# RWKV scan: interleaved order of the two directions' score jobs, all XV products moved ahead of CT, and the norm-out and bonus steps moved after the inverse levels

A Trainium2 kernel in raw Bass, reviewed for correctness before it was run.

## The reference

~~~python
import math
import jax, jax.numpy as jnp
from jax import lax
import numpy as np
D_MODEL = 1024
BATCH = 1
SEQ = 128
DEPTH = 2
DEC_BATCH = 1
DEC_SEQ = 512
PAST_LEN = 128
GRID_W = 64
N_MIXERS = 2
N_A_LAYERS = (DEPTH + 1) // 2
N_B_LAYERS = DEPTH // 2
EXPAND = 2
D_INNER = EXPAND * D_MODEL
HYENA_ORDER = 2
FILTER_EMB = 33
FILTER_BANDS = (FILTER_EMB - 1) // 2
FILTER_HIDDEN = 64
DECAY_TARGET = 1e-2
FAST_DECAY_PCT = 0.3
SLOW_DECAY_PCT = 1.5
MIN_DECAY = math.log(DECAY_TARGET) / SLOW_DECAY_PCT
MAX_DECAY = math.log(DECAY_TARGET) / FAST_DECAY_PCT
HEAD_SIZE = 64
N_HEADS = D_INNER // HEAD_SIZE
DECAY_LORA = 64
ICLR_LORA = 64
N_SHIFT_MIX = 6
NORM_EPS = 1e-6
GN_EPS = 64e-5
kernel_name = "hyena_rwkv7_prefix_diffusion_step"
def _rms_norm(x, g):
    xf = x.astype(jnp.float32)
    y = xf * lax.rsqrt(jnp.mean(xf * xf, axis=-1, keepdims=True) + NORM_EPS)
    return (y * g.astype(jnp.float32)).astype(x.dtype)
def _adaln(cond, w, b):
    m = jax.nn.silu(cond) @ w + b
    shift, scale, gate = jnp.split(m, 3, axis=-1)
    return shift[:, None, :], scale[:, None, :], gate[:, None, :]
def _short_conv(u, w, b):
    up = jnp.pad(u, ((0, 0), (1, 1), (0, 0)))
    return up[:, :-2] * w[0] + up[:, 1:-1] * w[1] + up[:, 2:] * w[2] + b
def _hyena_filter_spectrum(L, w1, b1, w2, b2, w3, b3, freq, w4):
    f32 = jnp.float32
    t = jnp.linspace(0.0, 1.0, L, dtype=f32)[:, None]
    pos = jnp.arange(L, dtype=f32)[:, None]
    bands = jnp.linspace(1e-4, FILTER_BANDS - 1, FILTER_BANDS, dtype=f32)[None, :]
    ang = (2.0 * math.pi / L) * pos * bands
    feats = jnp.concatenate([t, jnp.cos(ang), -jnp.sin(ang)], axis=-1)
    fr = freq.astype(f32)
    hid = jnp.sin(fr * (feats @ w1.astype(f32) + b1.astype(f32)))
    hid = jnp.sin(fr * (hid @ w2.astype(f32) + b2.astype(f32)))
    hid = jnp.sin(fr * (hid @ w3.astype(f32) + b3.astype(f32)))
    h = (hid @ w4.astype(f32)).reshape(L, 2, HYENA_ORDER, D_INNER)
    deltas = jnp.abs(jnp.linspace(MIN_DECAY, MAX_DECAY, D_INNER, dtype=f32))
    h = h * jnp.exp(-t[:, :, None, None] * deltas)
    h_f, h_b = h[:, 0], h[:, 1]
    taps = jnp.concatenate([h_f, jnp.zeros_like(h_f[:1]), h_b[:0:-1]], axis=0)
    return jnp.fft.rfft(taps, axis=0)
def _long_conv(u, spec, bias):
    L = u.shape[1]
    n = 2 * L
    U = jnp.fft.rfft(u, n=n, axis=1)
    y = jnp.fft.irfft(U * spec[None], n=n, axis=1)[:, :L]
    return y + u * bias
def _hyena_mixer(h, P, j):
    f32 = jnp.float32
    L = h.shape[1]
    E = D_INNER
    proj = h @ P["hy_w_in"][j] + P["hy_b_in"][j]
    vx, zg = proj[..., : 3 * E], proj[..., 3 * E:]
    vx = _short_conv(vx, P["hy_conv_w"][j], P["hy_conv_b"][j])
    v, x1, x2 = jnp.split(vx, 3, axis=-1)
    spec = _hyena_filter_spectrum(L, P["hy_f_w1"][j], P["hy_f_b1"][j], P["hy_f_w2"][j], P["hy_f_b2"][j],
                                  P["hy_f_w3"][j], P["hy_f_b3"][j], P["hy_f_freq"][j], P["hy_f_w4"][j])
    fft_bias = P["hy_fft_bias"][j].astype(f32)
    y = v.astype(f32)
    for o, gate in enumerate((x1, x2)):
        y = gate.astype(f32) * _long_conv(y, spec[:, o], fft_bias[o])
    y = y.astype(h.dtype) * jax.nn.silu(zg)
    return y @ P["hy_w_out"][j] + P["hy_b_out"][j]
def _shift_context(x):
    half = x.shape[-1] // 2
    prev = jnp.pad(x[:, :-1, :half], ((0, 0), (1, 0), (0, 0)))
    nxt = jnp.pad(x[:, 1:, half:], ((0, 0), (0, 1), (0, 0)))
    return jnp.concatenate([prev, nxt], axis=-1)
def _shift_grid(x):
    B, L, D = x.shape
    rows = L // GRID_W
    q = D // 4
    g = x.reshape(B, rows, GRID_W, D)
    left = jnp.pad(g[:, :, :-1, :q], ((0, 0), (0, 0), (1, 0), (0, 0)))
    right = jnp.pad(g[:, :, 1:, q:2 * q], ((0, 0), (0, 0), (0, 1), (0, 0)))
    up = jnp.pad(g[:, :-1, :, 2 * q:3 * q], ((0, 0), (1, 0), (0, 0), (0, 0)))
    down = jnp.pad(g[:, 1:, :, 3 * q:], ((0, 0), (0, 1), (0, 0), (0, 0)))
    return jnp.concatenate([left, right, up, down], axis=-1).reshape(B, L, D)
def _wkv7_scan(r, w, k, v, a, b, s0, reverse):
    def step(S, inp):
        r_t, w_t, k_t, v_t, a_t, b_t = inp
        sa = jnp.einsum("bhvk,bhk->bhv", S, a_t)
        S = S * w_t[:, :, None, :] + sa[..., :, None] * b_t[..., None, :] + v_t[..., :, None] * k_t[..., None, :]
        return S, jnp.einsum("bhvk,bhk->bhv", S, r_t)
    xs = tuple(jnp.moveaxis(t, 1, 0) for t in (r, w, k, v, a, b))
    s_fin, ys = lax.scan(step, s0.astype(jnp.float32), xs, reverse=reverse)
    return jnp.moveaxis(ys, 0, 1), s_fin
def _rwkv_mixer(h, h_shift, s0_f, s0_b, P, j):
    f32 = jnp.float32
    B, L, _ = h.shape
    xx = h_shift - h
    mu = P["rw_mu"][j]
    xr, xw, xk, xv, xa, xg = (h + xx * mu[m] for m in range(N_SHIFT_MIX))
    r = (xr @ P["rw_w_r"][j]).astype(f32)
    k = (xk @ P["rw_w_k"][j]).astype(f32)
    v = (xv @ P["rw_w_v"][j]).astype(f32)
    zg = xg @ P["rw_w_z"][j]
    w_lo = jnp.tanh(jnp.einsum("bld,zdr->zblr", xw, P["rw_w1"][j]))
    w_raw = (P["rw_w0"][j][:, None, None, :] + jnp.einsum("zblr,zre->zble", w_lo, P["rw_w2"][j])).astype(f32)
    decay = jnp.exp(-jnp.exp(-jax.nn.softplus(-w_raw) - 0.5))
    a_lo = jnp.einsum("bld,zdr->zblr", xa, P["rw_a1"][j])
    iclr = jax.nn.sigmoid((P["rw_a0"][j][:, None, None, :]
                           + jnp.einsum("zblr,zre->zble", a_lo, P["rw_a2"][j])).astype(f32))
    k_k = P["rw_k_k"][j].astype(f32)
    k_a = P["rw_k_a"][j].astype(f32)
    heads = lambda t: t.reshape(t.shape[:-1] + (N_HEADS, HEAD_SIZE))
    kk = heads(k * k_k)
    kk = kk / jnp.maximum(jnp.sqrt(jnp.sum(kk * kk, axis=-1, keepdims=True)), 1e-12)
    k_dir = heads(k[None] * (1.0 + (iclr - 1.0) * k_a))
    r_h, v_h = heads(r), heads(v)
    decay_h, iclr_h = heads(decay), heads(iclr)
    o_f, s_f = _wkv7_scan(r_h, decay_h[0], k_dir[0], v_h, -kk, kk * iclr_h[0], s0_f, False)
    o_b, s_b = _wkv7_scan(r_h, decay_h[1], k_dir[1], v_h, -kk, kk * iclr_h[1], s0_b, True)
    o = o_f + o_b
    mean = jnp.mean(o, axis=-1, keepdims=True)
    var = jnp.mean(jnp.square(o - mean), axis=-1, keepdims=True)
    o = (o - mean) * lax.rsqrt(var + GN_EPS)
    bonus = jnp.einsum("blhn,zblhn,zhn->blh", r_h, k_dir, P["rw_r_k"][j].astype(f32))[..., None] * v_h
    o = (o.reshape(B, L, D_INNER) * P["rw_gn_w"][j].astype(f32) + P["rw_gn_b"][j].astype(f32)
         + bonus.reshape(B, L, D_INNER))
    out = (o.astype(h.dtype) * jax.nn.silu(zg)) @ P["rw_w_o"][j]
    return out, s_f, s_b
def _trunk(x, cond, shift_fn, init_fwd, init_bwd, P):
    B = x.shape[0]
    fin_f, fin_b = [], []
    for i in range(DEPTH):
        shift, scale, gate = _adaln(cond, P["ada_w"][i], P["ada_b"][i])
        h = _rms_norm(x, P["norm_pre"][i]) * (1.0 + scale) + shift
        j = i // N_MIXERS
        if i % N_MIXERS == 0:
            out = _hyena_mixer(h, P, j)
        else:
            if init_fwd is None:
                s0_f = jnp.zeros((B, N_HEADS, HEAD_SIZE, HEAD_SIZE), jnp.float32)
                s0_b = jnp.zeros((B, N_HEADS, HEAD_SIZE, HEAD_SIZE), jnp.float32)
            else:
                s0_f, s0_b = init_fwd[:, j], init_bwd[:, j]
            out, s_f, s_b = _rwkv_mixer(h, shift_fn(h), s0_f, s0_b, P, j)
            fin_f.append(s_f)
            fin_b.append(s_b)
        x = x + gate * _rms_norm(out, P["norm_post"][i])
    return x, fin_f, fin_b
def setup_inputs(seed: int = 0) -> dict:
    key = jax.random.key(seed)
    ks = iter(jax.random.split(key, 64))
    f32 = jnp.float32
    nrm = lambda shape, s: jax.random.normal(next(ks), shape, f32) * s
    uni = lambda shape, lo, hi: jax.random.uniform(next(ks), shape, f32, lo, hi)
    D, E, H, N = D_MODEL, D_INNER, N_HEADS, HEAD_SIZE
    NA, NB, FH = N_A_LAYERS, N_B_LAYERS, FILTER_HIDDEN
    inp = {}
    inp["x_prompt"] = nrm((BATCH, SEQ, D), 1.0)
    inp["x_sample"] = nrm((DEC_BATCH, DEC_SEQ, D), 1.0)
    inp["state_rwkv_fwd"] = nrm((DEC_BATCH, NB, H, N, N), 0.3)
    inp["state_rwkv_bwd"] = nrm((DEC_BATCH, NB, H, N, N), 0.3)
    inp["c"] = nrm((DEC_BATCH, D), 1.0)
    inp["c_ctx"] = nrm((D,), 1.0)
    inp["ada_w"] = nrm((DEPTH, D, 3 * D), D ** -0.5)
    inp["ada_b"] = nrm((DEPTH, 3 * D), 0.02)
    inp["norm_pre"] = 1.0 + nrm((DEPTH, D), 0.05)
    inp["norm_post"] = 1.0 + nrm((DEPTH, D), 0.05)
    inp["hy_w_in"] = nrm((NA, D, 4 * E), D ** -0.5)
    inp["hy_b_in"] = nrm((NA, 4 * E), 0.02)
    inp["hy_conv_w"] = nrm((NA, 3, 3 * E), 3 ** -0.5)
    inp["hy_conv_b"] = nrm((NA, 3 * E), 0.02)
    inp["hy_f_w1"] = nrm((NA, FILTER_EMB, FH), FILTER_EMB ** -0.5)
    inp["hy_f_b1"] = nrm((NA, FH), 0.1)
    inp["hy_f_w2"] = nrm((NA, FH, FH), FH ** -0.5)
    inp["hy_f_b2"] = nrm((NA, FH), 0.1)
    inp["hy_f_w3"] = nrm((NA, FH, FH), FH ** -0.5)
    inp["hy_f_b3"] = nrm((NA, FH), 0.1)
    inp["hy_f_freq"] = 1.0 + nrm((NA, FH), 0.1)
    inp["hy_f_w4"] = nrm((NA, FH, 2 * HYENA_ORDER * E), FH ** -0.5)
    inp["hy_fft_bias"] = nrm((NA, HYENA_ORDER, E), 0.5)
    inp["hy_w_out"] = nrm((NA, E, D), E ** -0.5)
    inp["hy_b_out"] = nrm((NA, D), 0.02)
    inp["rw_mu"] = uni((NB, N_SHIFT_MIX, D), 0.0, 1.0)
    inp["rw_w_r"] = nrm((NB, D, E), D ** -0.5)
    inp["rw_w_k"] = nrm((NB, D, E), D ** -0.5)
    inp["rw_w_v"] = nrm((NB, D, E), D ** -0.5)
    inp["rw_w_z"] = nrm((NB, D, E), D ** -0.5)
    inp["rw_w0"] = uni((NB, 2, E), -4.0, 0.0)
    inp["rw_w1"] = nrm((NB, 2, D, DECAY_LORA), D ** -0.5)
    inp["rw_w2"] = nrm((NB, 2, DECAY_LORA, E), 0.1 * DECAY_LORA ** -0.5)
    inp["rw_a0"] = nrm((NB, 2, E), 0.5)
    inp["rw_a1"] = nrm((NB, 2, D, ICLR_LORA), D ** -0.5)
    inp["rw_a2"] = nrm((NB, 2, ICLR_LORA, E), 0.5 * ICLR_LORA ** -0.5)
    inp["rw_k_k"] = 0.85 + nrm((NB, E), 0.05)
    inp["rw_k_a"] = 1.0 + nrm((NB, E), 0.05)
    inp["rw_r_k"] = nrm((NB, 2, H, N), 0.1)
    inp["rw_gn_w"] = 1.0 + nrm((NB, E), 0.05)
    inp["rw_gn_b"] = nrm((NB, E), 0.02)
    inp["rw_w_o"] = nrm((NB, E, D), E ** -0.5)
    return inp
def reference(x_prompt, x_sample, state_rwkv_fwd, state_rwkv_bwd, c, c_ctx, ada_w, ada_b, norm_pre, norm_post,
              hy_w_in, hy_b_in, hy_conv_w, hy_conv_b, hy_f_w1, hy_f_b1, hy_f_w2, hy_f_b2, hy_f_w3, hy_f_b3,
              hy_f_freq, hy_f_w4, hy_fft_bias, hy_w_out, hy_b_out, rw_mu, rw_w_r, rw_w_k, rw_w_v, rw_w_z,
              rw_w0, rw_w1, rw_w2, rw_a0, rw_a1, rw_a2, rw_k_k, rw_k_a, rw_r_k, rw_gn_w, rw_gn_b, rw_w_o):
    P = dict(ada_w=ada_w, ada_b=ada_b, norm_pre=norm_pre, norm_post=norm_post,
             hy_w_in=hy_w_in, hy_b_in=hy_b_in, hy_conv_w=hy_conv_w, hy_conv_b=hy_conv_b,
             hy_f_w1=hy_f_w1, hy_f_b1=hy_f_b1, hy_f_w2=hy_f_w2, hy_f_b2=hy_f_b2, hy_f_w3=hy_f_w3, hy_f_b3=hy_f_b3,
             hy_f_freq=hy_f_freq, hy_f_w4=hy_f_w4, hy_fft_bias=hy_fft_bias, hy_w_out=hy_w_out, hy_b_out=hy_b_out,
             rw_mu=rw_mu, rw_w_r=rw_w_r, rw_w_k=rw_w_k, rw_w_v=rw_w_v, rw_w_z=rw_w_z,
             rw_w0=rw_w0, rw_w1=rw_w1, rw_w2=rw_w2, rw_a0=rw_a0, rw_a1=rw_a1, rw_a2=rw_a2,
             rw_k_k=rw_k_k, rw_k_a=rw_k_a, rw_r_k=rw_r_k, rw_gn_w=rw_gn_w, rw_gn_b=rw_gn_b, rw_w_o=rw_w_o)
    y_prompt, fin_f, fin_b = _trunk(x_prompt, c_ctx[None, :], _shift_context, None, None, P)
    new_state_fwd = jnp.stack(fin_f, axis=1)
    new_state_bwd = jnp.stack(fin_b, axis=1)
    y_sample, _, _ = _trunk(x_sample, c, _shift_grid, state_rwkv_fwd, state_rwkv_bwd, P)
    return (y_prompt, y_sample, new_state_fwd, new_state_bwd)
_drawn_inputs = setup_inputs
def setup_inputs(seed=0):
    import zlib
    import numpy as np
    out = dict(_drawn_inputs(seed))
    spreads = {}
    factors = {'state_rwkv_fwd': 7.039,
     'state_rwkv_bwd': 7.774,
     'hy_b_out': 24.547,
     'rw_w1': 2.896,
     'rw_w2': 3.219,
     'rw_gn_w': 3.01,
     'rw_gn_b': 7.614}
    for name, (base, spread) in spreads.items():
        noise = np.random.default_rng([zlib.crc32(name.encode()), seed]).standard_normal(out[name].shape)
        drawn = base * np.exp(spread * noise) if base else spread * noise
        out[name] = __import__('jax').numpy.asarray(drawn.astype(out[name].dtype))
    for name, factor in factors.items():
        out[name] = (out[name] * factor).astype(out[name].dtype)
    return out
~~~

## The kernel before

This version passed the check below.

Parts that the change does not touch are left out, as marked.

~~~python
import concourse.bass as bass
from concourse import mybir
from contextlib import ExitStack
import numpy as np
F32 = mybir.dt.float32
ALU = mybir.AluOpType
ACT = mybir.ActivationFunctionType
MUL, ADD, SUB = ALU.mult, ALU.add, ALU.subtract
P = 128
D = 1024
E = 2048
LS, LP = 512, 128
T = LS + LP
NT = T // P
KD = D // P
KE = E // P
GRID = 64
ROWS = LS // GRID
HID = 64
EMB = 33
C = 64
NC = T // C
CS = LS // C
LEVELS = 6
CB = 512
NB = E // CB
EPS = 1e-6
GN_EPS = 64e-5
DECAY_MAX = float(np.exp(-0.5))
TAB = {}
# ... lines 31 to 35 left out
TAB_N = _at
DFT = {}
# ... lines 38 to 41 left out
DFT_N = _at
class Steps:
    def __init__(self, nc, stack, name, marks, by=1):
        self.sem = stack.enter_context(nc.semaphore(name))
# ... lines 46 to 84 left out
def modulation(nc, A, G, M):
    mm, stt, ts, tt, act = make_ops(nc)
    ps, tab, col = G["ps"], G["tab"], G["col"]
    with ExitStack() as st:
        sb = lambda n, s: st.enter_context(nc.sbuf_tensor(n, s, F32))
# ... lines 90 to 92 left out
        RING = 3
# ... lines 94 to 97 left out
        s_small = st.enter_context(nc.semaphore("mod_vectors_loaded"))
        s_tab = st.enter_context(nc.semaphore("mod_tables_loaded"))
        s_aw = [st.enter_context(nc.semaphore(f"mod_weights_{k}")) for k in range(RING)]
        s_out = st.enter_context(nc.semaphore("mod_gate_stored"))
# ... lines 102 to 204 left out
def load_norm(nc, A, G, M, l, hT):
    mm, stt, ts, tt, act = make_ops(nc)
    ps, tab = G["ps"], G["tab"]
    with ExitStack() as st:
        sb = lambda n, s: st.enter_context(nc.sbuf_tensor(f"{n}{l}", s, F32))
        x, sq, ss, rs = sb("nx", [P, NT, D]), sb("nsq", [P, D]), sb("nss", [P, NT]), sb("nrs", [P, NT])
        sx = [st.enter_context(nc.semaphore(f"norm{l}_x{j}")) for j in range(NT)]
# ... lines 212 to 253 left out
def filter_hidden(nc, A, G, M):
    mm, stt, ts, tt, act = make_ops(nc)
    ps, tab, fcol, hid = G["ps"], G["tab"], G["fcol"], G["hid"]
    ROUND = 1.5 * 2 ** 23
    HI = 6.28125
    LO = 2 * np.pi - HI
    with ExitStack() as st:
        sb = lambda n, s: st.enter_context(nc.sbuf_tensor(n, s, F32))
# ... lines 262 to 264 left out
        s_w = st.enter_context(nc.semaphore("filter_weights_loaded"))
# ... lines 266 to 302 left out
def hyena_in(nc, A, G, M, hT):
# ... lines 304 to 307 left out
    with ExitStack() as st:
        sb = lambda n, s: st.enter_context(nc.sbuf_tensor(n, s, F32))
        w = [sb(f"hw{s}", [P, KD, P]) for s in range(4)]
        PADN = LS + LP + 3
# ... lines 312 to 316 left out
        s_w = [st.enter_context(nc.semaphore(f"hy_weights_{s}")) for s in range(4)]
        s_o = [st.enter_context(nc.semaphore(f"hy_stored_{s}")) for s in range(3)]
        s_f = [st.enter_context(nc.semaphore(f"hy_store_buffer_free_{s}")) for s in range(3)]
        s_z = st.enter_context(nc.semaphore("hy_pad_cleared"))
# ... lines 321 to 419 left out
def hyena_conv(nc, A, G, M):
# ... lines 421 to 424 left out
    JOBS = [("filt", 0, j) for j in range(NT)] + [("fix", 0)] + [("H", 0, q) for q in range(5)] + [("X", 0, q) for q in range(5)] \
# ... lines 426 to 428 left out
    with ExitStack() as st:
        sb = lambda n, s: st.enter_context(nc.sbuf_tensor(n, s, F32))
# ... lines 431 to 438 left out
        H = sb("H", [P, 2, NT, CB])
        X = sb("X", [P, 2, NT, CB])
        Y = sb("Y", [P, 2, NT, CB])
# ... lines 442 to 449 left out
        s_l = {n: st.enter_context(nc.semaphore(f"conv_loaded_{n}")) for n in loads}
        s_dft = st.enter_context(nc.semaphore("conv_dft_loaded"))
        s_y = st.enter_context(nc.semaphore("conv_stored"))
        s_f = st.enter_context(nc.semaphore("conv_store_buffer_free"))
        pe_, ac_, dv_ = (Steps(nc, st, f"conv_{n}", M) for n in ("pe", "act", "dve"))
        with nc.Block() as block:
# ... lines 456 to 482 left out
            def _(pe):
                pe_.start(pe)
                pe.wait_ge(s_dft, 16)
                with pe.Fori(0, NB) as i:
                    for n, job in enumerate(JOBS):
                        if n >= 4:
                            pe.wait_ge(dv_.sem, dv_.now(("ev", JOBS[n - 4]), i))
                        else:
                            last_user = max(m for m in range(len(JOBS)) if m % 4 == n)
                            pe.wait_ge(dv_.sem, dv_.before(("ev", JOBS[last_user]), i))
                        q = pair[slot[job]]
                        kind, o = job[0], job[1]
# ... lines 495 to 655 left out
def out_proj(nc, A, G, M, l, w_dram):
    mm, stt, ts, tt, act = make_ops(nc)
    ps = G["ps"]
    HALF = D // 2
    RING = 6
    with ExitStack() as st:
        sb = lambda n, s: st.enter_context(nc.sbuf_tensor(f"{n}{l}", s, F32))
# ... lines 663 to 669 left out
        s_y = [st.enter_context(nc.semaphore(f"out{l}_y{k}")) for k in range(4)]
        s_w = [st.enter_context(nc.semaphore(f"out{l}_w{k}")) for k in range(RING)]
        s_x = st.enter_context(nc.semaphore(f"out{l}_x_loaded"))
        s_o = st.enter_context(nc.semaphore(f"out{l}_stored"))
# ... lines 674 to 745 left out
def rwkv_in(nc, A, G, M, hT):
# ... lines 747 to 749 left out
    MIX = {"r": 0, "w": 1, "k": 2, "v": 3, "a": 4, "z": 5}
    BIG = ("r", "k", "v", "z")
    SEQ = ("w", "a") + BIG
    U = 4
    with ExitStack() as st:
        sb = lambda n, s: st.enter_context(nc.sbuf_tensor(n, s, F32))
# ... lines 756 to 761 left out
        s_lw = st.enter_context(nc.semaphore("rw_lora_loaded"))
        s_w = [st.enter_context(nc.semaphore(f"rw_weights_{u}")) for u in range(U)]
        s_o = [st.enter_context(nc.semaphore(f"rw_stored_{u}")) for u in range(U)]
        s_f = [st.enter_context(nc.semaphore(f"rw_store_buffer_free_{u}")) for u in range(U)]
# ... lines 766 to 770 left out
        ROUNDS = KE // U
# ... lines 772 to 886 left out
def rwkv_scan(nc, A, G, M):
    mm, stt, ts, tt, act = make_ops(nc)
    ps, tab, col = G["ps"], G["tab"], G["col"]
    T_ = lambda n: tab[:, TAB[n][0]:TAB[n][1]]
    ident, heads, chunk = T_("ident"), T_("heads"), T_("chunk")
    between = T_("between").rearrange("p (l n) -> p l n", l=LEVELS)
    chosen = T_("chosen").rearrange("p (l n) -> p l n", l=LEVELS)
    HALVES = (slice(0, 64), slice(64, 128))
    NU = 2 * NC
    GROUPS = [slice(4 * g, 4 * g + 4) for g in range(NU // 4)]
    G4 = [(0, 4), (4, 4), (8, 2)]
    SIDES = [slice(d * NC + c0, d * NC + c0 + n) for d in range(2) for c0, n in G4]
    side_of = lambda u: [u < us.stop for us in SIDES].index(True)
    RING = 6
    JOBS = [("V", g, "act") for g in range(3)]
    JOBS += [(n, g, "act") for n in ("tb", "tk", "ta") for g in range(5)]
    JOBS += [(n, g, "dve") for g in range(6) for n in ("Mb", "Mk")]
    JOBS += [("XV", g, "act") for g in range(3)] + [("CT", g, "act") for g in range(3)]
    FILL = {(2, 0): [("XV", 3)], (2, 1): [("XV", 4)]}
    for lv in range(1, LEVELS):
        JOBS += [((n, lv), g, "dve") for g in range(3) for n in "TY"] + [(n, g, "act") for n, g in FILL.get((lv, 0), [])]
        JOBS += [(("Z", lv), g, "dve") for g in range(3)] + [(n, g, "act") for n, g in FILL.get((lv, 1), [])]
    JOBS += [("TX", g, "act") for g in range(5)] + [("TA", g, "act") for g in range(5)]
    BANK = {(n, g): q % RING for q, (n, g, _) in enumerate(JOBS)}
    OWNER = {(n, g): e for n, g, e in JOBS}
    LORAS = [(1, 0), (1, 1), (0, 0), (0, 1)]
    LORA_AT = [(3, 1), (4, 0), (4, 1), (5, 0)]
    unit = lambda d, c: d * NC + c
    CHAINS = [("s", 0, list(range(CS)), 0), ("s", 1, list(range(CS - 1, -1, -1)), 0),
              ("p", 0, list(range(CS, NC)), 0), ("p", 1, list(range(NC - 1, CS - 1, -1)), 2)]
    UB = {("s", 0): (3, 0), ("s", 1): (3, 1), ("p", 0): (3, 2), ("p", 1): (3, 2)}
    SB = {("s", 0): (4, 0), ("s", 1): (5, 0), ("p", 0): (5, 1), ("p", 1): (5, 1)}
    place = lambda ps, at: ps[:, at[0], at[1] * P:(at[1] + 1) * P]
    O_QUOTA = 3
    has_u = lambda s, m: not (s == "p" and m == 0)
    has_s = lambda s, m: not (s == "s" and m == CS - 1)
    STEPS = [[(s, d, n - at, cs) for s, d, cs, at in CHAINS if 0 <= n - at < len(cs)] for n in range(CS)]
    with ExitStack() as st:
        sb = lambda n, s: st.enter_context(nc.sbuf_tensor(n, s, F32))
# ... lines 926 to 933 left out
        e2 = two("e2")
        kk, kr, bon, o = (sb(f"e_{n}", [P, T]) for n in ("kk", "kr", "bon", "o"))
        osq, ostd = e3
        pcd, pcd_next = sb("e_pcd", [P, NU]), sb("e_pcd_next", [P, NU])
# ... lines 938 to 941 left out
        V = sb("e_Vt", [P, NC, P])
        QA, AK = sb("QA", [P, NU, 2, P]), sb("AK", [P, NU, 2, P])
        Q, Arb, Aak, Ark = QA[:, :, 0, :], QA[:, :, 1, :], AK[:, :, 0, :], AK[:, :, 1, :]
        BDv, S_at = Q, Aak
        F = Q[:, NC:NU, :]
        M1, CT, TX = sb("M1", [P, NC, P]), sb("CT", [P, NC, P]), sb("TX", [P, NU, P])
        C_ = M1
        TA = At
# ... lines 950 to 953 left out
        s_l = {n: st.enter_context(nc.semaphore(f"scan_loaded_{n}")) for n in names}
        s_y = st.enter_context(nc.semaphore("scan_y_stored"))
        s_n = st.enter_context(nc.semaphore("scan_state_stored"))
        s_fy = st.enter_context(nc.semaphore("scan_y_buffer_free"))
        s_fn = st.enter_context(nc.semaphore("scan_state_buffer_free"))
        s_z = st.enter_context(nc.semaphore("scan_cleared"))
        kinds = lambda what: {n: Steps(nc, st, f"scan_{what}_{n}", M) for n in ("pe", "act", "dve")}
        main, prep, post = kinds("main"), kinds("prep"), kinds("post")
        wide = ps[:, 6:8, :].rearrange("p b n -> p (b n)")
        half = lambda a, h: a[HALVES[h], :].rearrange("p (c t) -> p c t", t=C)
        def waits(eng):
# ... lines 965 to 970 left out
        def begin(*steps):
            for s in steps:
                s.n = 0
        def skip(eng, s, n):
            eng.sem_inc(s.sem, n)
            s.n += n
        with nc.Block() as block:
            @block.sync
            def _(sp):
# ... lines 980 to 987 left out
                def load_rest(j, i=None):
                    ch = bass.ds(j * P, P)
                    rows = A["rkvz_d"]
                    if i is not None:
                        sp.wait_ge(post["dve"].sem, post["dve"].now("bonus", i))
                    sp.dma_start(v[:, :], rows[2, ch, :]).then_inc(s_l["v"], 16)
                    sp.dma_start(r[:, :], rows[0, ch, :]).then_inc(s_l["r"], 16)
                    for d, src in enumerate(("state_rwkv_fwd", "state_rwkv_bwd")):
                        state = A[src][0, 0].rearrange("h v k -> (h v) k")
                        for h in range(2):
                            sp.dma_start(st0[HALVES[h], d, HALVES[h]], state[bass.ds(j * P + 64 * h, 64), :]).then_inc(s_l["st"], 16)
                def body(i, has_post, has_prep):
                    if has_prep:
                        load_keys(i + 1)
# ... lines 1002 to 1010 left out
            def _(po):
# ... lines 1012 to 1017 left out
                def store_y(i):
# ... lines 1019 to 1021 left out
                    po.sem_inc(s_fy, 1)
                def body(i, has_post, has_prep):
                    if has_post:
                        store_y(i)
# ... lines 1026 to 1037 left out
            def _(pe):
# ... lines 1039 to 1042 left out
                def lora(q, d, j):
                    w_, lo = ((lw2, "wlo"), (la2, "alo"))[q]
                    mm(wide[:, 0:LS], w_[HALVES[d], :], G[lo][HALVES[d], 0:LS])
                    prep["pe"].did(mm(wide[:, LS:T], w_[HALVES[d], :], G[lo][HALVES[d], LS:T]), ("lora", q, d))
                def norms(j):
                    wait(prep["act"], "kk2", j)
                    mm(wide[:, 0:LS], heads, e2[1][:, 0:LS])
                    prep["pe"].did(mm(wide[:, LS:T], heads, e2[1][:, LS:T]), "ss")
                def states(j):
                    wait(prep["act"], "norm", j)
# ... lines 1053 to 1056 left out
                def head_sum(src, label):
                    mm(wide[:, 0:LS], heads, src[:, 0:LS])
                    post["pe"].did(mm(wide[:, LS:T], heads, src[:, LS:T]), label)
                def body(i, has_post, has_prep):
                    j = i + 1
                    D_ = lambda label: wait(main["dve"], label, i)
                    A_ = lambda label: wait(main["act"], label, i)
# ... lines 1064 to 1068 left out
                    def job(n, g, units, fill, after=()):
                        after = list(after)
                        q = JOBS.index((n, g, OWNER[n, g]))
                        if q == 0:
                            pe.wait_ge(main["dve"].sem, main["dve"].before("O", i))
                            pe.wait_ge(main["act"].sem, main["act"].before("stn", i))
                        elif q >= RING:
                            pn, pg, owner = JOBS[q - RING]
                            after.append((owner, (pn, pg)))
                        last_of(after)
# ... lines 1079 to 1082 left out
                    wait(prep["act"], "BDv", i)
                    for g, (c0, n) in enumerate(G4):
                        job("V", g, slice(c0, c0 + n), lambda out, u: nc.tensor.transpose(out, BDv[:, u, :], ident))
                    for n, src in (("tb", BDb[:, :, :]), ("tk", BDk[:, :, :]), ("ta", BDar[:, :, 0, :])):
                        wait(prep["dve" if n == "tk" else "act"], {"tb": "BDb", "tk": "BDk", "ta": "BDa"}[n], i)
                        for g, us in enumerate(GROUPS):
                            job(n, g, us, lambda out, u, src=src: nc.tensor.transpose(out, src[:, u, :], ident))
                    wait(prep["dve"], "ar", i)
                    both = lambda u: decays[:, :, u // NC, u % NC * C:(u % NC + 1) * C]
                    for g, us in enumerate(SIDES):
                        job("Mb", g, us, lambda out, u: mm(out, BDb[:, u, :], both(u)))
                        job("Mk", g, us, lambda out, u: mm(out, BDk[:, u, :], both(u)))
                    def scores_v(g):
                        job("XV", g, GROUPS[g], lambda out, u: mm(out, Aak[:, u, :], V[:, u % NC, :]),
                            (("act", ("V", 2)), ("dve", ("Mk", side_of(4 * g + 3)))))
                    for g in range(3):
                        scores_v(g)
                    chunks = [slice(c0, c0 + n) for c0, n in G4]
                    for g, cs in enumerate(chunks):
                        job("CT", g, cs, lambda out, c: nc.tensor.transpose(out, C_[:, c, :], ident), (("dve", ("C", g)),))
                    def fill(lv, part):
                        for n, g in FILL.get((lv, part), []):
                            scores_v(g)
                        if (lv, part) == (1, 1):
                            if has_post:
                                wait(prep["act"], "S0", i)
                                head_sum(o, "mean")
                            else:
                                skip(pe, post["pe"], 2)
                        if (lv, part) == (2, 1) and has_post:
                            wait(post["act"], "sq", i)
                            head_sum(osq, "var")
                        if (lv, part) in LORA_AT and has_prep:
                            n = LORA_AT.index((lv, part))
                            if n:
                                wait(prep["act"], ("lora", *LORAS[n - 1]), j)
                            else:
                                if has_post:
                                    wait(post["dve"], "varv", i)
                                else:
# ... lines 1123 to 1126 left out
                    for lv in range(1, LEVELS):
                        for g, cs in enumerate(chunks):
                            job(("T", lv), g, cs, lambda out, c: nc.tensor.transpose(out, F[:, c, :], ident),
                                (("dve", "F0" if lv == 1 else (("Z", lv - 1), g)),))
                            job(("Y", lv), g, cs, lambda out, c: mm(out, CT[:, c, :], M1[:, c, :]),
                                (("dve", ("M1", lv, g)), ("act", ("CT", g))))
                        fill(lv, 0)
                        for g, cs in enumerate(chunks):
                            job(("Z", lv), g, cs, lambda out, c: mm(out, M2T[:, c, :], Y[:, c, :]),
                                (("dve", (("T", lv), g)), ("dve", (("Y", lv), g))))
                        fill(lv, 1)
                    for g, us in enumerate(GROUPS):
                        job("TX", g, us, lambda out, u: mm(out, Q[:, u, :], TX[:, u, :]), (("dve", ("Q", g)), ("act", ("XV", g))))
                    if has_prep:
                        wait(prep["act"], ("lora", *LORAS[-1]), j)
                    wait(post["dve"], "bonus_in", i)
                    head_sum(bon, "bonus")
                    for g, us in enumerate(GROUPS):
                        job("TA", g, us, lambda out, u: mm(out, At[:, u, :], Q[:, u, :]))
                    if has_prep:
                        wait(post["dve"], "bonus", i)
                        norms(j)
                    A_(("TA", 4))
                    terms = []
                    for n, chains in enumerate(STEPS):
                        for s, d, m, cs in chains:
                            c, u = cs[m], unit(d, cs[m])
                            terms.append((0, c, V[:, c, :], Ark[:, u, :]))
                            terms.append((0 if m == 0 and s == "p" else 2 * n + 1, c, TX[:, u, :], Arb[:, u, :]))
                            if m:
                                terms.append((2 * n, c, S_at[:, u, :], BDar[:, u, 1, :]))
# ... lines 1158 to 1206 left out
                states(0)
                def counted(i, has_post, has_prep):
                    begin(main["pe"], post["pe"], prep["pe"])
                    body(i, has_post, has_prep)
# ... lines 1211 to 1217 left out
            def _(a):
# ... lines 1219 to 1222 left out
                def sigmoid(q, d, j):
                    wait(prep["pe"], ("lora", q, d), j)
                    wait(prep["dve"], "pcl", j)
                    dst = (ld, kd)[q][d]
                    prep["act"].did(act(dst[:, :], wide[:, 0:T], ACT.Sigmoid, bias=pcl[:, 2 * q + d:2 * q + d + 1]), ("lora", q, d))
                def norm(j):
                    wait(prep["pe"], "ss", j)
                    wait(post["dve"], "bonus_in", j - 1)
                    prep["act"].did(act(kr[:, :], wide[:, 0:T], ACT.Sqrt), "norm")
                def scaled_keys(j):
                    wait(prep["dve"], "pcl", j)
# ... lines 1234 to 1247 left out
                def expand(label, dst, src, after, j):
                    for d in range(2):
                        wait(prep["dve"], (after, d), j)
                        us = slice(d * NC, (d + 1) * NC)
                        for h in range(2):
                            prep["act"].did(act(dst[HALVES[h], us, HALVES[h]], src(d, h), ACT.Copy), label)
                def blocks(j):
                    expand("BDb", BDb, lambda d, h: half(ld[d], h), "b", j)
# ... lines 1256 to 1261 left out
                def body(i, has_post, has_prep):
                    begin(main["act"], post["act"], prep["act"])
                    j = i + 1
                    def take(n, g, dst):
                        wait(main["pe"], (n, g), i)
                        size = dst.shape[1] * P
                        main["act"].did(act(dst, ps[:, BANK[n, g], 0:size].rearrange("p (c n) -> p c n", n=P), ACT.Copy), (n, g))
                    for g, (c0, n) in enumerate(G4):
                        take("V", g, V[:, c0:c0 + n, :])
                    for n, dst in (("tb", Bt), ("tk", Kt), ("ta", At)):
                        for g, us in enumerate(GROUPS):
                            take(n, g, dst[:, us, :])
                    for g in range(3):
                        take("XV", g, TX[:, GROUPS[g], :])
                    for g, (c0, n) in enumerate(G4):
                        take("CT", g, CT[:, c0:c0 + n, :])
                    if has_prep:
                        scaled_keys(j)
                    if not has_post:
                        skip(a, post["act"], 2)
                    for lv in range(1, LEVELS):
                        for part in range(2):
                            for n, g in FILL.get((lv, part), []):
                                take(n, g, TX[:, GROUPS[g], :])
                            if has_post and (lv, part) == (1, 1):
                                wait(post["dve"], "oc", i)
                                post["act"].did(act(osq[:, :], o[:, :], ACT.Square), "sq")
                            if has_post and (lv, part) == (2, 1):
                                wait(post["dve"], "varv", i)
                                post["act"].did(act(ostd[:, :], ostd[:, :], ACT.Sqrt), "gstd")
                            if has_prep and (lv, part) in LORA_AT:
                                sigmoid(*LORAS[LORA_AT.index((lv, part))], j)
                    for g, us in enumerate(GROUPS):
                        take("TX", g, TX[:, us, :])
                    for g, us in enumerate(GROUPS):
                        take("TA", g, TA[:, us, :])
                    if has_prep:
                        norm(j)
# ... lines 1300 to 1311 left out
                wait(prep["pe"], "ss", 0)
                prep["act"].did(act(kr[:, :], wide[:, 0:T], ACT.Sqrt), "norm")
                exps(0)
                values(0)
# ... lines 1316 to 1325 left out
            def _(v_):
                wait = waits(v_)
                for s in (main, prep, post):
                    s["dve"].start(v_)
                w0a0 = col[:, 2, 96:128].rearrange("p (q k) -> p q k", k=KE)
                rest = col[:, 3, :].rearrange("p (q k) -> p q k", k=KE)
                vec = nc.vector
                column = lambda a, j: a[:, :, bass.ds(j, 1)].rearrange("p s o -> p (s o)")
                v_.wait_ge(s_z, 6)
                def linker(s, i):
                    def link(ins, label=None):
                        s["dve"].did(ins, label)
                        v_.wait_ge(s["dve"].sem, s["dve"].here(i))
                    return link
                def columns(j):
                    link = linker(prep, j)
                    prep["dve"].did(vec.tensor_copy(pcl[:, 0:2], column(w0a0, j)))
                    link(vec.tensor_copy(pcl[:, 2:8], column(rest[:, 0:6, :], j)), "pcl")
# ... lines 1344 to 1355 left out
                def keys(j):
# ... lines 1357 to 1359 left out
                    for q in range(4):
                        cols = slice(q * T // 4, (q + 1) * T // 4)
                        prep["dve"].did(vec.reciprocal(kr[:, cols], kr[:, cols]))
                        yield
                    v_.wait_ge(prep["dve"].sem, prep["dve"].here(j))
                    link(tt(kk[:, :], kk[:, :], kr[:, :], MUL), "kk")
                    yield
# ... lines 1367 to 1372 left out
                def key_dir(j, d):
                    link = linker(prep, j)
                    wait(prep["act"], ("lora", 1, d), j)
                    link(tt(ld[d][:, :], kk[:, :], kd[d][:, :], MUL))
                    yield
                    link(ts(kd[d][:, :], kd[d][:, :], pcl[:, 5:6], omka[:, :], MUL, ADD))
                    v_.wait_ge(s_l["k"], j * 16 + 16)
                    link(tt(kd[d][:, :], kd[d][:, :], k[:, :], MUL), "kd")
                    yield
                    if d == 0:
                        link(ts(kr[:, :], kd[d][:, :], pcl[:, 6:7], None, MUL))
                    else:
                        link(stt(kr[:, :], kd[d][:, :], pcl[:, 7:8], kr[:, :], MUL, ADD))
                    yield
                def tilde_bk(j, d):
# ... lines 1388 to 1395 left out
                def ends(j):
                    wait(prep["dve"], "end", j)
                    linker(prep, j)(vec.tensor_copy(pcd[:, :], pcd_next[:, :]))
                def tilde_ar(j):
                    v_.wait_ge(s_l["r"], j * 16 + 16)
                    for d in range(2):
                        prep["dve"].did(stt(e3[d][:, :], kk[:, :], -1.0, e3[d][:, :], MUL, MUL), ("a", d))
# ... lines 1403 to 1408 left out
                def norm_mean(i):
                    link = linker(post, i)
                    wait(post["pe"], "mean", i)
                    post["dve"].did(vec.tensor_copy(gpc[:, :], column(rest[:, 6:8, :], i - 1)))
                    link(stt(o[:, :], wide[:, 0:T], -1.0 / 64, o[:, :], MUL, ADD), "oc")
                def norm_var(i):
                    wait(post["pe"], "var", i)
                    post["dve"].did(ts(ostd[:, :], wide[:, 0:T], 1.0 / 64, GN_EPS, MUL, ADD), "varv")
                def norm_rstd(i, part):
                    wait(post["act"], "gstd", i)
                    cols = slice(part * T // 2, (part + 1) * T // 2)
                    post["dve"].did(vec.reciprocal(ostd[:, cols], ostd[:, cols]))
                def norm_scale(i):
                    link = linker(post, i)
                    v_.wait_ge(post["dve"].sem, post["dve"].here(i))
                    link(tt(o[:, :], o[:, :], ostd[:, :], MUL))
                    link(ts(o[:, :], o[:, :], gpc[:, 0:1], gpc[:, 1:2], MUL, ADD))
                def norm_out(i):
                    linker(post, i)(tt(o[:, :], o[:, :], bon[:, :], ADD))
                    v_.wait_ge(s_l["z"], i * 16)
                    post["dve"].did(tt(o[:, :], o[:, :], z[:, :], MUL), "y")
                def post_steps(lv, part, i):
                    for at, step in {(1, 1): norm_mean, (2, 1): norm_var, (3, 0): lambda i: norm_rstd(i, 0),
                                     (3, 1): lambda i: norm_rstd(i, 1), (4, 0): norm_scale, (5, 0): norm_out}.items():
                        if at == (lv, part):
                            step(i)
                def body(i, has_post, has_prep):
                    begin(main["dve"], post["dve"], prep["dve"])
                    j = i + 1
                    md = main["dve"]
                    link = linker(main, i)
                    def wide_mask(m, n):
                        return m.rearrange("p (o n) -> p o n", o=1).to_broadcast([P, n, m.shape[1]])
                    def take_scores(n, g, us):
                        wait(main["pe"], (n, g), i)
                        cnt = us.stop - us.start
                        mask = T_(("mk_f", "mk_b")[us.start // NC]).rearrange("p (q n) -> p q n", q=2)
                        for h in range(2):
                            hh = HALVES[h]
                            src = ps[hh, BANK[n, g], 0:cnt * P].rearrange("p (c q t) -> p c q t", c=cnt, q=2)
                            m = mask[hh, :, hh].rearrange("p (o q) t -> p o q t", o=1).to_broadcast([C, cnt, 2, C])
                            md.did(tt({"Mb": QA, "Mk": AK}[n][hh, us, :, hh], src, m, MUL), (n, g))
                    def product(n, g):
                        wait(main["pe"], (n, g), i)
                        c0, cnt = G4[g]
                        return slice(c0, c0 + cnt), ps[:, BANK[n, g], 0:cnt * P].rearrange("p (c n) -> p c n", c=cnt)
                    def choose(lv, g):
                        cs = slice(G4[g][0], G4[g][0] + G4[g][1])
                        md.did(tt(M1[:, cs, :], F[:, cs, :], wide_mask(chosen[:, lv, :], G4[g][1]), MUL), ("M1", lv, g))
                    for g, us in enumerate(SIDES):
                        take_scores("Mb", g, us)
                        take_scores("Mk", g, us)
                    v_.wait_ge(md.sem, md.here(i))
                    groups = [slice(c0, c0 + n) for c0, n in G4]
                    for g, cs in enumerate(groups):
                        md.did(tt(C_[:, cs, :], Q[:, cs, :], F[:, cs, :], ADD), ("C", g))
                    for g, cs in enumerate(groups):
                        v_.wait_ge(md.sem, md.now(("C", g), i))
                        md.did(tt(F[:, cs, :], C_[:, cs, :], wide_mask(between[:, 0, :], cs.stop - cs.start), MUL), ("F", g))
                    for g, cs in enumerate(groups):
                        v_.wait_ge(md.sem, md.now(("F", g), i))
                        md.did(tt(F[:, cs, :], F[:, cs, :], wide_mask(ident, cs.stop - cs.start), ADD), "F0")
                    v_.wait_ge(md.sem, md.here(i))
                    wait(main["pe"], ("CT", 2), i)
                    for g in range(3):
                        choose(1, g)
                    if has_prep:
                        columns(j)
                    for lv in range(1, LEVELS):
                        for g in range(3):
# ... lines 1479 to 1481 left out
                            md.did(tt(Y[:, cs, :], src, wide_mask(between[:, lv, :], src.shape[1]), MUL), (("Y", lv), g))
                        if has_post:
                            post_steps(lv, 0, i)
                        for g in range(3):
                            cs, src = product(("Z", lv), g)
                            md.did(tt(F[:, cs, :], F[:, cs, :], src, ADD), (("Z", lv), g))
                            if lv < LEVELS - 1 and g:
                                v_.wait_ge(md.sem, md.now((("Z", lv), g - 1), i))
                                choose(lv + 1, g - 1)
                        v_.wait_ge(md.sem, md.here(i))
                        if lv < LEVELS - 1:
                            choose(lv + 1, 2)
                        if has_post:
                            post_steps(lv, 1, i)
                        if lv == 5:
                            if not has_post:
                                skip(v_, post["dve"], POST_STEPS)
                            post["dve"].did(tt(bon[:, :], kr[:, :], r[:, :], MUL), "bonus_in")
                    for d in range(2):
                        for g, (c0, cnt) in enumerate(G4):
                            us = slice(d * NC + c0, d * NC + c0 + cnt)
                            md.did(tt(Q[:, us, :], F[:, c0:c0 + cnt, :], wide_mask(T_(("mk_f", "mk_b")[d])[:, P:2 * P], cnt), MUL),
                                   ("Q", us.stop // 4 - 1))
                    wait(post["pe"], "bonus", i)
                    linker(post, i)(tt(bon[:, :], wide[:, 0:T], v[:, :], MUL), "bonus")
                    if has_prep:
                        sums(j, 0)
                        sums(j, 1)
                    later = key_steps(j) if has_prep else iter(())
                    wait(main["act"], ("TX", 4), i)
                    for n, chains in enumerate(STEPS):
                        slot = {(s, d): q for q, (s, d, m, cs) in enumerate(chains)}
                        for s, d, m, cs in chains:
                            u = unit(d, cs[m])
                            if (m == 0 and s == "p") or (s == "s" and m == CS - 1):
                                continue
                            if m == 0:
                                wait(prep["act"], "S0", i)
                            state = S0[:, d, :] if m == 0 else S_at[:, u, :]
                            md.did(ts(Sd[:, slot[s, d], :], state, pcd[:, u:u + 1], None, MUL))
                        for s, d, m, cs in chains:
                            u = unit(d, cs[m])
                            if not has_u(s, m):
                                continue
                            wait(main["pe"], [("U", s2, d2, m2) for s2, d2, m2, _ in chains if has_u(s2, m2)][-1], i)
                            md.did(tt(TX[:, u, :], place(ps, UB[s, d]), TX[:, u, :], ADD), ("U", s, d, m))
                        for s, d, m, cs in chains:
                            u = unit(d, cs[m])
# ... lines 1530 to 1542 left out
                    if has_prep:
                        ends(j)
                    v_.wait_ge(s_fy, i + 1)
                    for g, (c0, n) in enumerate(G4):
                        wait(main["pe"], ("O", g), i)
# ... lines 1548 to 1551 left out
                POST_STEPS = 9
# ... lines 1553 to 1557 left out
                ends(0)
                rounds(v_, body)
                begin(post["dve"])
                norm_mean(KE)
                norm_var(KE)
                norm_rstd(KE, 0)
                norm_rstd(KE, 1)
                norm_scale(KE)
                norm_out(KE)
def rwkv(nc, A, G, M):
    with ExitStack() as st:
        for n in ("wlo", "alo"):
            G[n] = st.enter_context(nc.sbuf_tensor(n, [P, T], F32))
        with nc.sbuf_tensor("hT1", [P, KD, T], F32) as hT:
# ... lines 1572 to 1574 left out
def program(nc, A, M):
    with ExitStack() as st:
        G = {}
        G["ps"] = st.enter_context(nc.psum_tensor("ps", [P, 8, 512], F32))
        for n, s in (("tab", [P, TAB_N]), ("col", [P, 4, P]), ("fcol", [HID, 4]),
                     ("scl", [P, 2, KD, 2]), ("shf", [P, 2, KD, 2])):
            G[n] = st.enter_context(nc.sbuf_tensor(n, s, F32))
        modulation(nc, A, G, M)
        with ExitStack() as s1:
            G["hid"] = s1.enter_context(nc.sbuf_tensor("hid", [HID, T], F32))
            filter_hidden(nc, A, G, M)
            with nc.sbuf_tensor("hT0", [P, KD, T], F32) as hT:
# ... lines 1587 to 1594 left out
def constants():
# ... lines 1596 to 1608 left out
    put("chunk", np.tile((np.arange(T) % C != 0).astype(f), (P, 1)))
# ... lines 1610 to 1636 left out
STAGE = 2
SCRATCH = {"vx_d": [2, T, E], "g_d": [E, T], "y_d": [E, T], "x1_d": [T, D], "gate_d": [2, 2, D], "rkvz_d": [4, E, T]}
OUTS = {"y_prompt": [1, LP, D], "y_sample": [1, LS, D], "new_state_fwd": [1, 1, 32, 64, 64], "new_state_bwd": [1, 1, 32, 64, 64]}
def build(nc, shapes, marks, debug=()):
    A = {n: nc.dram_tensor(f"in_{n}", list(s), F32, kind="ExternalInput").ap() for n, s in shapes.items()}
    for n, s in SCRATCH.items():
        A[n] = nc.dram_tensor(f"scratch_{n}", s, F32, kind="ExternalOutput" if n in debug else "Internal").ap()
    for n, s in OUTS.items():
        A[n] = nc.dram_tensor(f"out_{n}", s, F32, kind="ExternalOutput").ap()
# ... lines 1646 to 1660 left out
~~~

## The change

The score products of the forward and backward units are issued alternately through `SIDE_ORDER = (0, 3, 1, 4, 2, 5)`, so matching chunks of both directions become available together. All five `XV` products now run straight after the scores, which removes the `FILL` interleaving from the inverse levels. On VectorE, `norm_out` and `bonus_in` move behind the `Q` masking, and the `sums` of the next channel block run while TensorE forms the bonus head sum. The aim is a shorter dependent chain in the levels and less idle time around the bonus.

~~~diff
--- before.py
+++ after.py
@@ -895,18 +895,18 @@
     NU = 2 * NC
     GROUPS = [slice(4 * g, 4 * g + 4) for g in range(NU // 4)]
     G4 = [(0, 4), (4, 4), (8, 2)]
     SIDES = [slice(d * NC + c0, d * NC + c0 + n) for d in range(2) for c0, n in G4]
+    SIDE_ORDER = (0, 3, 1, 4, 2, 5)
     side_of = lambda u: [u < us.stop for us in SIDES].index(True)
     RING = 6
     JOBS = [("V", g, "act") for g in range(3)]
     JOBS += [(n, g, "act") for n in ("tb", "tk", "ta") for g in range(5)]
-    JOBS += [(n, g, "dve") for g in range(6) for n in ("Mb", "Mk")]
-    JOBS += [("XV", g, "act") for g in range(3)] + [("CT", g, "act") for g in range(3)]
-    FILL = {(2, 0): [("XV", 3)], (2, 1): [("XV", 4)]}
+    JOBS += [(n, g, "dve") for g in SIDE_ORDER for n in ("Mb", "Mk")]
+    JOBS += [("XV", g, "act") for g in range(5)] + [("CT", g, "act") for g in range(3)]
     for lv in range(1, LEVELS):
-        JOBS += [((n, lv), g, "dve") for g in range(3) for n in "TY"] + [(n, g, "act") for n, g in FILL.get((lv, 0), [])]
-        JOBS += [(("Z", lv), g, "dve") for g in range(3)] + [(n, g, "act") for n, g in FILL.get((lv, 1), [])]
+        JOBS += [((n, lv), g, "dve") for g in range(3) for n in "TY"]
+        JOBS += [(("Z", lv), g, "dve") for g in range(3)]
     JOBS += [("TX", g, "act") for g in range(5)] + [("TA", g, "act") for g in range(5)]
     BANK = {(n, g): q % RING for q, (n, g, _) in enumerate(JOBS)}
     OWNER = {(n, g): e for n, g, e in JOBS}
     LORAS = [(1, 0), (1, 1), (0, 0), (0, 1)]
@@ -1088,22 +1088,21 @@
                         for g, us in enumerate(GROUPS):
                             job(n, g, us, lambda out, u, src=src: nc.tensor.transpose(out, src[:, u, :], ident))
                     wait(prep["dve"], "ar", i)
                     both = lambda u: decays[:, :, u // NC, u % NC * C:(u % NC + 1) * C]
-                    for g, us in enumerate(SIDES):
+                    for g in SIDE_ORDER:
+                        us = SIDES[g]
                         job("Mb", g, us, lambda out, u: mm(out, BDb[:, u, :], both(u)))
                         job("Mk", g, us, lambda out, u: mm(out, BDk[:, u, :], both(u)))
                     def scores_v(g):
                         job("XV", g, GROUPS[g], lambda out, u: mm(out, Aak[:, u, :], V[:, u % NC, :]),
                             (("act", ("V", 2)), ("dve", ("Mk", side_of(4 * g + 3)))))
-                    for g in range(3):
+                    for g in range(5):
                         scores_v(g)
                     chunks = [slice(c0, c0 + n) for c0, n in G4]
                     for g, cs in enumerate(chunks):
                         job("CT", g, cs, lambda out, c: nc.tensor.transpose(out, C_[:, c, :], ident), (("dve", ("C", g)),))
                     def fill(lv, part):
-                        for n, g in FILL.get((lv, part), []):
-                            scores_v(g)
                         if (lv, part) == (1, 1):
                             if has_post:
                                 wait(prep["act"], "S0", i)
                                 head_sum(o, "mean")
@@ -1270,9 +1269,9 @@
                         take("V", g, V[:, c0:c0 + n, :])
                     for n, dst in (("tb", Bt), ("tk", Kt), ("ta", At)):
                         for g, us in enumerate(GROUPS):
                             take(n, g, dst[:, us, :])
-                    for g in range(3):
+                    for g in range(5):
                         take("XV", g, TX[:, GROUPS[g], :])
                     for g, (c0, n) in enumerate(G4):
                         take("CT", g, CT[:, c0:c0 + n, :])
                     if has_prep:
@@ -1280,10 +1279,8 @@
                     if not has_post:
                         skip(a, post["act"], 2)
                     for lv in range(1, LEVELS):
                         for part in range(2):
-                            for n, g in FILL.get((lv, part), []):
-                                take(n, g, TX[:, GROUPS[g], :])
                             if has_post and (lv, part) == (1, 1):
                                 wait(post["dve"], "oc", i)
                                 post["act"].did(act(osq[:, :], o[:, :], ACT.Square), "sq")
                             if has_post and (lv, part) == (2, 1):
@@ -1428,9 +1425,9 @@
                     v_.wait_ge(s_l["z"], i * 16)
                     post["dve"].did(tt(o[:, :], o[:, :], z[:, :], MUL), "y")
                 def post_steps(lv, part, i):
                     for at, step in {(1, 1): norm_mean, (2, 1): norm_var, (3, 0): lambda i: norm_rstd(i, 0),
-                                     (3, 1): lambda i: norm_rstd(i, 1), (4, 0): norm_scale, (5, 0): norm_out}.items():
+                                     (3, 1): lambda i: norm_rstd(i, 1), (4, 0): norm_scale}.items():
                         if at == (lv, part):
                             step(i)
                 def body(i, has_post, has_prep):
                     begin(main["dve"], post["dve"], prep["dve"])
@@ -1454,11 +1451,11 @@
                         return slice(c0, c0 + cnt), ps[:, BANK[n, g], 0:cnt * P].rearrange("p (c n) -> p c n", c=cnt)
                     def choose(lv, g):
                         cs = slice(G4[g][0], G4[g][0] + G4[g][1])
                         md.did(tt(M1[:, cs, :], F[:, cs, :], wide_mask(chosen[:, lv, :], G4[g][1]), MUL), ("M1", lv, g))
-                    for g, us in enumerate(SIDES):
-                        take_scores("Mb", g, us)
-                        take_scores("Mk", g, us)
+                    for g in SIDE_ORDER:
+                        take_scores("Mb", g, SIDES[g])
+                        take_scores("Mk", g, SIDES[g])
                     v_.wait_ge(md.sem, md.here(i))
                     groups = [slice(c0, c0 + n) for c0, n in G4]
                     for g, cs in enumerate(groups):
                         md.did(tt(C_[:, cs, :], Q[:, cs, :], F[:, cs, :], ADD), ("C", g))
@@ -1492,22 +1489,23 @@
                         if lv < LEVELS - 1:
                             choose(lv + 1, 2)
                         if has_post:
                             post_steps(lv, 1, i)
-                        if lv == 5:
-                            if not has_post:
-                                skip(v_, post["dve"], POST_STEPS)
-                            post["dve"].did(tt(bon[:, :], kr[:, :], r[:, :], MUL), "bonus_in")
                     for d in range(2):
                         for g, (c0, cnt) in enumerate(G4):
                             us = slice(d * NC + c0, d * NC + c0 + cnt)
                             md.did(tt(Q[:, us, :], F[:, c0:c0 + cnt, :], wide_mask(T_(("mk_f", "mk_b")[d])[:, P:2 * P], cnt), MUL),
                                    ("Q", us.stop // 4 - 1))
-                    wait(post["pe"], "bonus", i)
-                    linker(post, i)(tt(bon[:, :], wide[:, 0:T], v[:, :], MUL), "bonus")
+                    if has_post:
+                        norm_out(i)
+                    else:
+                        skip(v_, post["dve"], POST_STEPS)
+                    post["dve"].did(tt(bon[:, :], kr[:, :], r[:, :], MUL), "bonus_in")
                     if has_prep:
                         sums(j, 0)
                         sums(j, 1)
+                    wait(post["pe"], "bonus", i)
+                    linker(post, i)(tt(bon[:, :], wide[:, 0:T], v[:, :], MUL), "bonus")
                     later = key_steps(j) if has_prep else iter(())
                     wait(main["act"], ("TX", 4), i)
                     for n, chains in enumerate(STEPS):
                         slot = {(s, d): q for q, (s, d, m, cs) in enumerate(chains)}
~~~

## The check

The check is the build for the chip, then a run in the instruction-level simulator with its race detector on. The run must end, and the outputs must be finite and agree with the reference within bounds. The ways it can end:

A. it passes
B. a data race: two accesses to the same memory (SBUF, PSUM or DRAM) that nothing orders, a PSUM bank conflict among them
C. a semaphore race: a wait that different increments can meet, or an increment or clear that is not ordered with a wait and can change what the wait sees
D. deadlock or hang: instructions wait on each other for ever, whether the build finds the cycle, the simulator stops, or the run times out
E. NaN or inf turns up in an output or on the way
F. wrong values: finite, but they differ from the reference by more than the check allows
G. a read of memory that was never written or still holds another tile's data, or an access out of bounds
H. the build refuses the kernel: no space, an operand or instruction that the hardware rules do not allow, or a check of the builder such as low-precision accumulation
I. the chip stops the program with an error

## The review, before the run

**Job ring.** With the new list, `V` is q 0–2 and `tb`/`tk`/`ta` are 3–17. The scores are Mb0 18, Mk0 19, Mb3 20, Mk3 21, Mb1 22, Mk1 23, Mb4 24, Mk4 25, Mb2 26, Mk2 27, Mb5 28, Mk5 29. `XV0..4` are 30–34 and `CT` is 35–37. TensorE, VectorE and ScalarE all walk this order, so `BANK` agrees on every side. Each bank is reused only after its job q−6 was evacuated. No bank conflict or ring deadlock appears.

**Aak between the scores and XV (least trust).** VectorE writes Aak in `take_scores("Mk", g, SIDES[g])`, through `AK[hh, us, :, hh]`. TensorE reads it in `mm(out, Aak[:, u, :], V[:, u % NC, :])`. The order between them comes from `("dve", ("Mk", side_of(4 * g + 3)))`, which names only the side holding the last unit of the group. That covers a whole group only if lower-numbered sides finish earlier, which `SIDE_ORDER` no longer ensures.

- XV0 reads units 0–3, all in side 0, and waits for Mk0. Safe.
- XV1 reads units 4–7, all in side 1, and waits for Mk1. Safe.
- XV2 reads units 8–11. Units 8 and 9 are side 2 and units 10 and 11 are side 3. `side_of(11)` is 3, so the explicit wait is for Mk3, which is now the second side instead of the fourth.
- XV3 reads units 12–15, in sides 3 and 4, and waits for Mk4, which follows Mk3. Safe.
- XV4 reads units 16–19, in sides 4 and 5, and waits for Mk5, which is last. Safe.

The ring might still rescue XV2. Its q is 32, so `pn, pg, owner = JOBS[q - RING]` gives job 26, which is Mb2. VectorE evacuates Mb2 immediately before Mk2, so the strongest VectorE wait before XV2 stops one job short. TensorE's preceding jobs do not help: XV1 waits through its ring only for job 25, Mk4. The `V` wait concerns ScalarE. The first wait that covers Mk2 is XV3's ring wait on job 27, which comes after XV2 was issued.

Once both Mb2 halves are evacuated, TensorE may read Aak[:, 8, :] and Aak[:, 9, :] while VectorE is still writing them from Mk2. The Mk2 copies are two PSUM-source multiplies of 256 elements per partition. By the Trainium skill's VectorE page that is several hundred nanoseconds, so the accesses really can overlap. Stale values would be zeros from the initial clear, the scores that Mk2 wrote in an earlier trip, or, in unit 9, `S_at` contents from an earlier trip, since `BDv, S_at = Q, Aak`. They are finite but wrong; the detector should report the unordered pair before any comparison. `last_of` is not shown, but its inputs do not contain Mk2.

**Other reuse checked.**
- TX groups 3 and 4 are written earlier now. TensorE's q = 0 wait on the previous "O" and "stn" still places this after the old readers. Safe.
- Q and F: `v_.wait_ge(md.sem, md.here(i))` still follows all scores before `C_` is formed. Safe.
- `CT1`, `CT2` and the first T/Y jobs see `XV` bank predecessors released by ScalarE in the same order; `CT0` sees Mk5, released by VectorE. Safe.
- bon: the linked add in `norm_out` finishes before `bonus_in` overwrites it. TensorE's head sum waits for "bonus_in", and the write back waits for "bonus". Safe.
- Post counts: mean 2, variance 1, reciprocal 2, scale 2, out 2 make 9, which matches `POST_STEPS = 9` in the skipped trip. Safe.
- `sums` before the bonus wait needs the last sigmoid, which TensorE and ScalarE reach at level 5 without needing "bonus". No cycle. Its body is hidden, a small residual risk.
- PSUM banks 6 and 7: `norms(j)` still waits for "bonus". Safe.
- Shapes, dtypes and allocations are unchanged, so the build should pass.

Chances: A 5%, B 86%, C 1%, D 2%, E 1%, F 4%, G 1%, H 0%, I 0%.

Forecast: B.

## The result

The version failed with a data race.

~~~text
RaceCondition: Single-core race (core 0)
READ(AK) without proper synchronization with prior op WRITE(AK) which is DVE instruction #783, but this READ is only synchronized with DVE instructions through #782.
Prior Instruction I-6470 : DVE TensorTensor wait:S[scan_main_pe]>=161 out=[dt.float32@AK_set+2048:[[5120, 64], [128, 4], [1, 64]]] in=[dt.float32@ps_set+1536:[[4096, 64], [1, 256]], dt.float32@tab_set+256:[[2944, 64], [0, 2], [128, 2], [1, 64]]] op=AluOpType.mult  update:S[scan_main_dve]++1
Current Instruction I-3830 :  PE Matmult wait:S[scan_main_act]>=40 out=[dt.float32@ps_set+1024:[[4096, 128], [1, 128]]] in=[dt.float32@e_Vt_set+1024:[[1280, 128], [1, 128]], dt.float32@AK_set+2048:[[5120, 128], [1, 128]]] start_tensor_calc=True stop_tensor_calc=True tile_size=(128, 128) tile_position=(0, 0) 
~~~

## The repair

A later version passed the same check. Against the failing version:

~~~diff
--- before.py
+++ after.py
@@ -1089,19 +1089,19 @@
                             job(n, g, us, lambda out, u, src=src: nc.tensor.transpose(out, src[:, u, :], ident))
                     wait(prep["dve"], "ar", i)
                     both = lambda u: decays[:, :, u // NC, u % NC * C:(u % NC + 1) * C]
                     for g in SIDE_ORDER:
                         us = SIDES[g]
                         job("Mb", g, us, lambda out, u: mm(out, BDb[:, u, :], both(u)))
                         job("Mk", g, us, lambda out, u: mm(out, BDk[:, u, :], both(u)))
                     def scores_v(g):
                         job("XV", g, GROUPS[g], lambda out, u: mm(out, Aak[:, u, :], V[:, u % NC, :]),
-                            (("act", ("V", 2)), ("dve", ("Mk", side_of(4 * g + 3)))))
+                            (("act", ("V", 2)), ("dve", ("Mk", side_of(4 * g))), ("dve", ("Mk", side_of(4 * g + 3)))))
                     for g in range(5):
                         scores_v(g)
                     chunks = [slice(c0, c0 + n) for c0, n in G4]
                     for g, cs in enumerate(chunks):
                         job("CT", g, cs, lambda out, c: nc.tensor.transpose(out, C_[:, c, :], ident), (("dve", ("C", g)),))
                     def fill(lv, part):
                         if (lv, part) == (1, 1):
                             if has_post:
                                 wait(prep["act"], "S0", i)
~~~

## Why

**The fault.** `SIDE_ORDER = (0, 3, 1, 4, 2, 5)` changed the order in which VectorE fills Aak. The wait in `scores_v` still named only the side of the group's last unit: `("dve", ("Mk", side_of(4 * g + 3)))`. With sides in rising order, that wait also covered every lower side. With the new order it does not.

The sides end before units 4, 8, 10, 14, 18 and 20. Group 2 is units 8 to 11, so units 8 and 9 lie in side 2 and units 10 and 11 in side 3. `side_of(11)` is 3.

In the earlier version Mk2 was job 23 and Mk3 was job 25, so waiting for Mk3 was enough. In the failing version Mk3 is job 21, Mb2 is job 26 and Mk2 is job 27. `XV` group 2 is job 32, and its ring predecessor `JOBS[q - RING]` is job 26, Mb2. That ring wait is the later of its two VectorE waits, and it stops just before Mk2.

**The message.** These facts in it match this count.

- The prior write goes to `AK_set+2048`. One unit of AK is 2 × 128 = 256 elements, so this is unit 8. It covers 64 partitions and four blocks of 64, which is two units times two matrices. It is the first half of Mk2.
- Its source is `ps_set+1536`, which is bank 3, and 27 % 6 = 3.
- The current matmul writes `ps_set+1024`, which is bank 2, and 32 % 6 = 2. It reads `e_Vt_set+1024`, which is V chunk 8, and AK unit 8. It is the first product of `XV` group 2.
- `take_scores` issues two instructions per job. Number 783 is the first half of Mk2 and 782 the last half of Mb2. The read is "only synchronized with DVE instructions through #782", the limit that the ring wait sets.

The wait printed on the matmul is on `scan_main_act`. It fits the `("act", ("V", 2))` entry, which orders V and says nothing about AK.

**The repair.** It adds `("dve", ("Mk", side_of(4 * g)))`. For group 2 this is Mk2, so TensorE waits until both halves are written. A group of four units touches at most two sides here, and its first and last units name both of them: (0, 0), (1, 1), (2, 3), (3, 4) and (4, 5). The dependency no longer relies on the order of the sides. Only group 2 gains a real wait, since Mk4 already followed Mk3 and Mk5 already followed Mk4. This cures the missing order rather than hiding it from the checker, because the added wait is on the completion of the reported write. The later version passed.

**What has nothing to do with it.** The repaired version keeps `SIDE_ORDER`, the early `XV` groups 3 and 4, the removal of `FILL`, and the moved `norm_out`, `bonus_in` and `sums`. Moving `XV` groups 3 and 4 could not matter for this read, because job 32 and its ring predecessor do not depend on where those two groups stand. Waiting for Mk5, the last score job in the new order, before every `XV`, or returning to the old side order, would also close the gap (not run).

**Not settled.** The body of `last_of` is left out, so its choice among several waits on one engine is inferred from the message and the pass. The loop trip of the reported pair is not counted here. No run shows the numerical size of a stale read.

## On a chip

Yes, it could do harm: TensorE could read units 8 and 9 of Aak while VectorE is still writing them, giving wrong TX for the forward prompt chunks and so wrong prompt output and forward state. This rests on the code and on the Trainium skill's architecture overview, which says that engines run in parallel and that accesses to the same memory without synchronisation are a real hazard. No chip run is shown.

## The review in hindsight

The review was right, and it found the exact pair. The deciding step was to list, for each `XV` group, which sides its units fall in and to compare them with the new order: "`side_of(11)` is 3, so the explicit wait is for Mk3, which is now the second side instead of the fourth."

It then tested whether another wait closed the gap. It computed job 32 − 6 = 26, Mb2, and concluded that the strongest VectorE wait "stops one job short". The tool reported the same boundary between Mb2 and Mk2, as #783 against #782. It also excluded the earlier TensorE waits and the ScalarE wait on V, the only wait printed on the failing matmul. The repair adds the missing Mk2 wait. No real flaw shows in this chain.

## What to carry to other kernels

When a change reorders the producers of a buffer, recheck every wait that names one producer to stand for several: such a wait holds only while the named one finishes last. List the units each consumer reads, map them to producers, and compare positions in the new order. Then check whether the ring's reuse wait covers the rest by count, since here it ended one job short. Naming every producer that a consumer touches makes the wait independent of their order.
